# Modulated transformer block: two FFNs around a state-space and convolution mixer

A Trainium2 kernel in Tile, and a series of changes to it. Each change is traced through the code, then its result is given.

The kernel runs a feed-forward block, a mixer of a state-space scan (`s5_pair`) and a gated convolution (`conv`), and a second feed-forward block, with scales and gates from `ada_*`. In the feed-forward and projection products each float32 operand is split into a high and a low part, multiplied as three matmuls in one PSUM bank, and the large products of `g_lat` and `d_lat` are formed as seven block products each. Generators are interleaved by hand: `step` advances a background `fill` inside the main loops. Tiles come from tagged pools, among them twelve `t2` slots in SBUF and eight one-bank `ps` slots in PSUM, and dependencies between engines are derived from the order of accesses in the code.

## The inputs

The reference program's inputs, by name, type and shape:

~~~text
x: float32 [1, 1024, 1024]
c: float32 [1, 1024]
ctx: float32 [1, 256, 1024]
c_ctx: float32 [1024]
w_ada: float32 [1, 1024, 9216]
b_ada: float32 [1, 9216]
ffn1_g_pre: float32 [1, 1024]
ffn1_g_post: float32 [1, 1024]
ffn1_w_gu: float32 [1, 1024, 5632]
ffn1_w_down: float32 [1, 2816, 1024]
mix_g_pre: float32 [1, 1024]
mix_g_post: float32 [1, 1024]
w_in: float32 [1, 1024, 2048]
conv_w: float32 [1, 3, 512]
ssm_lam_re: float32 [1, 2, 32, 64]
ssm_lam_im: float32 [1, 2, 32, 64]
ssm_log_dt: float32 [1, 2, 32]
ssm_b_re: float32 [1, 2, 32, 64, 16]
ssm_b_im: float32 [1, 2, 32, 64, 16]
ssm_c_re: float32 [1, 2, 32, 16, 64]
ssm_c_im: float32 [1, 2, 32, 16, 64]
ssm_d: float32 [1, 512]
w_glu: float32 [1, 512, 512]
b_glu: float32 [1, 512]
w_out: float32 [1, 1024, 1024]
ffn2_g_pre: float32 [1, 1024]
ffn2_g_post: float32 [1, 1024]
ffn2_w_gu: float32 [1, 1024, 5632]
ffn2_w_down: float32 [1, 2816, 1024]
~~~

## The kernel

This version passes the check below. Parts that the changes do not touch are left out, as marked.

~~~python
import itertools
import math
from contextlib import ExitStack, nullcontext
import concourse.bass as bass
import concourse.tile as tile
from concourse import mybir
from concourse.masks import make_identity
F32 = mybir.dt.float32
F32R = mybir.dt.float32r
I32 = mybir.dt.int32
AF = mybir.ActivationFunctionType
OP = mybir.AluOpType
AX = mybir.AxisListType
P = 128
D = 1024
KT = D // P
DFF = 2816
NF = DFF // P
NT = 1024
NC = 256
EPS = 1e-6
G = 32
PAIRS = G // 2
H = 16
T8 = 8
CL = NT // T8
CC = NC // T8
PI = math.pi
BO, CO, EO, FO, TO = 0, 512, 1024, 1536, 1664
PW = 1920
class Lane:
    def __init__(self, tc, engine):
        self.tc = tc
        self.engine = engine
        self.on = False
        self.prev = None
    def __getattr__(self, name):
        f = getattr(self.engine, name)
        def call(*a, **kw):
            with self.tc.issue_after(self.prev) if self.on and self.prev else nullcontext():
                r = f(*a, **kw)
            self.prev = r.ins
            return r
        return call
class Lanes:
    def __init__(self, tc):
        nc = tc.nc
        for name in ("tensor", "vector", "scalar", "gpsimd", "sync"):
            setattr(self, name, Lane(tc, getattr(nc, name)))
    def order(self, on, *names):
        for name in names:
            getattr(self, name).on = on
class Kernel:
# ... lines 54 to 65 left out
    def nm(self, base):
        self.n += 1
        return f"{base}_{self.n}"
    def pool(self, name, bufs=1, **kw):
        return self.es.enter_context(self.tc.tile_pool(name=name, bufs=bufs, **kw))
    def t(self, pool, shape, tag, dt=F32, bufs=None):
        kw = {} if bufs is None else {"bufs": bufs}
        return pool.tile(shape, dt, tag=tag, name=self.nm(tag), **kw)
    def ring(self, tiles):
        self.tfree = list(tiles)
        self.tall = list(tiles)
    def ta(self):
        return self.tfree.pop(0)
    def td_(self, *tiles):
        self.tfree.extend(t for t in tiles if any(t is o for o in self.tall))
    def wr(self):
        w = self.wrs.pop(0)
        self.wrs.append(w)
        return w
    def z(self, shape=None, dt=F32):
        return self.t(self.zp, shape or [P, NT], "z", dt=dt)
    def t2(self, shape=None, dt=F32):
        return self.t(self.tp, shape or [P, 512], "t2", dt=dt, bufs=12)
    def wt(self, shape, dt=F32R):
        return self.t(self.wp, shape, "w", dt=dt)
    def ps(self):
        return self.psum.tile([P, 512], F32, tag="ps", name=self.nm("ps"))
    def step(self, n=1):
        if self.fill is None:
            return
        anchor = self.anchor
        with ExitStack() as es:
            es.enter_context(self.tc.high_priority(offset=-self.lag))
            for ins in self.floor:
                es.enter_context(self.tc.issue_after(ins))
            if self.pace:
                es.enter_context(self.tc.issue_after(anchor))
            for _ in range(n):
                if self.fill is not None:
                    try:
                        next(self.fill)
                    except StopIteration:
                        self.fill = None
        self.anchor = anchor
    def drain(self):
        while self.fill is not None:
            self.step()
    def load(self, dst, src):
        self.anchor = self.nc.sync.dma_start(dst, src).ins
    def paced(self, dst, src):
        with self.tc.issue_after(self.anchor):
            self.load(dst, src)
    def store(self, dst, src):
        self.nc.scalar.dma_start(dst, src)
    def tr(self, dst, src, n):
        self.nc.tensor.transpose(dst, src, self.ident[:n, :n])
    def split(self, hi, lo, src, e=None):
        self.nc.scalar.activation(hi, src, AF.Copy)
        self.last = (e or self.nc.vector).tensor_tensor(lo, src, hi.bitcast(F32), OP.subtract).ins
    def mul(self, o, a, b, e=None):
        (e or self.nc.vector).tensor_tensor(o, a, b, OP.mult)
    def add(self, o, a, b, e=None):
        (e or self.nc.vector).tensor_tensor(o, a, b, OP.add)
    def sub(self, o, a, b, e=None):
        (e or self.nc.vector).tensor_tensor(o, a, b, OP.subtract)
    def ts(self, o, a, s1, s2=None, op0=OP.mult, op1=OP.add):
        if s2 is None:
            self.nc.vector.tensor_scalar(o, a, s1, None, op0=op0)
        else:
            self.nc.vector.tensor_scalar(o, a, s1, s2, op0=op0, op1=op1)
    def stt(self, o, a, s, b, op0, op1):
        self.nc.vector.scalar_tensor_tensor(o, a, s, b, op0=op0, op1=op1)
    def setup(self):
        nc, i = self.nc, self.i
        self.cp = self.pool("cp")
        self.dr = self.pool("dr", space=bass.MemoryType.DRAM)
        self.psum = self.pool("psum", bufs=8, space=bass.MemoryType.PSUM)
# ... lines 143 to 149 left out
        dr = self.dr
        self.x1d = self.t(dr, [T8, CL, D], "x1d")
        self.x2d = self.t(dr, [T8, CL, D], "x2d")
        self.rowd = [self.t(dr, [KT, P], f"rowd{k}") for k in range(4)]
        self.pd = self.t(dr, [PAIRS, P, TO], "pd")
# ... lines 155 to 157 left out
        self.td = self.t(dr, [P, G, P], "td")
        self.ud = self.t(dr, [G * H, T8, CL], "ud")
        self.ucd = self.t(dr, [G * H, T8, CC], "ucd")
        self.yd = self.t(dr, [T8, H, G, CL], "yd")
        self.zd = [self.t(dr, [P, NT], f"zd{k}") for k in range(4)]
        self.t2d = [self.t(dr, [P, 512], f"t2d{k}") for k in range(NF // 2)]
        self.scd = [self.t(dr, [P, 4 * NC], f"scd{k}") for k in range(6)]
        self.sd = [[self.t(dr, [P, NT], f"sd{n}_{k}") for k in range(NF)] for n in range(2)]
        cp = self.cp
        rows = self.t2([16, P])
        self.load(rows[0:8, :], i["c"][0].rearrange("(k p) -> k p", p=P))
        self.load(rows[8:16, :], i["c_ctx"].rearrange("(k p) -> k p", p=P))
        self.ident = self.t(cp, [P, P], "ident")
        make_identity(self.tc.nc, self.ident)
        srow = self.t2([16, P])
        nc.scalar.activation(srow, rows, AF.Silu)
        pt = self.ps()
        self.tr(pt[:, :16], srow, 16)
        self.scol = self.t(cp, [P, 16], "scol")
        nc.vector.tensor_copy(self.scol, pt[:, :16])
        self.ones = self.t(cp, [P, 1], "ones")
        nc.gpsimd.memset(self.ones, 1.0)
        self.modc = {}
    def selector(self):
        nc, cp = self.nc, self.cp
        red = self.t(cp, [P, 32], "red")
        nc.vector.tensor_reduce(
            red, self.ident.rearrange("p (a j) -> p j a", j=32), axis=AX.X, op=OP.add
        )
        self.sel = self.t(cp, [P, P], "sel")
        for a in range(4):
            nc.vector.tensor_copy(self.sel[:, 32 * a : 32 * a + 32], red)
    def consts(self):
        nc, i, cp = self.nc, self.i, self.cp
        self.cols = self.t(cp, [P, 140], "cols")
        ra = self.t2([96, P])
        rb = self.t2([44, P])
        r = lambda a: a.rearrange("(k p) -> k p", p=P)
        self.load(ra[0:72, :], r(i["b_ada"][0]))
        yield
        for k, n in enumerate(("ffn1_g_pre", "mix_g_pre", "ffn2_g_pre")):
            self.load(ra[72 + 8 * k : 80 + 8 * k, :], r(i[n][0]))
# ... lines 200 to 217 left out
        self.bglu = cols[:, 136:140]
        self.hbglu = self.t(cp, [P, 4], "hbglu")
        self.ts(self.hbglu, self.bglu, 0.5)
        yield
    def ada_load(self, mod, kt, w):
        self.load(w, self.i["w_ada"][0, kt * P : (kt + 1) * P, mod * D : (mod + 1) * D])
        return w
    def ada_acc(self, acc, w, kt, cond):
        s = self.scol[:, 8 * cond + kt : 8 * cond + kt + 1]
        if kt == 0:
            self.ts(acc, w, s)
        else:
            self.stt(acc, w, s, acc, OP.mult, OP.add)
    def ada_col(self, acc, mod, cond):
        nc = self.nc
        tmp = self.ta()
        nc.vector.transpose(tmp, acc)
        red = self.t(self.cp, [P, 32], f"red{mod}_{cond}")
        nc.vector.tensor_reduce(
            red, tmp.rearrange("p (b j) -> p b j", j=32), axis=AX.X, op=OP.add
        )
        self.td_(tmp)
        yield
        pt = self.ps()
        nc.tensor.matmul(pt[:, :32], self.sel, red, start=True, stop=True)
        col = self.t(self.cp, [P, KT], f"mod{mod}_{cond}")
        for q in range(4):
            r = slice(32 * q, 32 * q + 32)
            self.add(
                col[r, :],
# ... lines 248 to 252 left out
    def ada_scale(self, mod, cond, k):
        col = self.modc[mod, cond]
        self.stt(col, col, 1.0, self.gpre(k), OP.add, OP.mult)
# ... lines 256 to 265 left out
    def gate_tile(self, slot):
        g = self.t(self.tp, [P, D], "gate", bufs=1)
        self.load(
            g, self.rowd[slot].rearrange("k p -> (k p)").partition_broadcast(P)
        )
        return g
# ... lines 272 to 310 left out
    def first_acc(self, mod, acc):
        for kt in range(KT):
            self.ada_acc(acc, self.ws[mod, kt // 2][:, kt % 2, :], kt, 0)
            yield
    def first_sum(self, mod, acc, pt):
        for k in range(4):
            c = 4 * mod + k
            self.nc.tensor.matmul(
                pt[:, c : c + 1], acc[:, k * P : (k + 1) * P], self.ones, start=True, stop=True
            )
    def first_cols(self, half, pt):
        sl = slice(4 * half, 4 * half + 4)
        b2 = self.cols[:, 0:16].rearrange("p (m k) -> p m k", m=2)
        self.add(self.mt[:, :, sl], pt[:, :8].rearrange("p (m k) -> p m k", m=2), b2[:, :, sl])
        self.stt(self.mt[:, 1, sl], self.mt[:, 1, sl], 1.0, self.gpre(0)[:, sl], OP.add, OP.mult)
# ... lines 326 to 355 left out
    def square(self, ss, k, x):
        junk = self.t2([P, D], dt=mybir.dt.bfloat16)
        self.nc.scalar.activation(junk, x, AF.Square, accum_out=ss[:, k : k + 1])
    def squares(self, xs):
        ss = self.t(self.sm, [P, 4], "ss")
        for k, x in enumerate(xs):
            self.square(ss, k, x)
        return ss[:, : len(xs)]
    def prenorm(self, *a):
        for _ in self.prenorm_g(*a):
            pass
    def normer(self, xs, ss, a, b):
        self.scale(xs, self.rsq(ss))
        return self.blocks(xs, a, b)
    def scale(self, xs, r, e=None):
        for k, x in enumerate(xs):
            if e is None:
                self.ts(x, x, r[:, k : k + 1])
            else:
                e.activation(x, x, AF.Copy, scale=r[:, k : k + 1])
# ... lines 376 to 378 left out
        def mm(kt):
            pt = self.ps()
            for k, xt in enumerate(xs):
                self.tr(pt[:, k * P : (k + 1) * P], xt[:, kt * P : (kt + 1) * P], P)
            return pt
        def one(kt, h, pt=None):
            pt = pt or mm(kt)
            nc.scalar.activation(
                h, pt[:, : n * P], AF.Identity, scale=a[:, kt : kt + 1], bias=b[:, kt : kt + 1]
            )
# ... lines 389 to 411 left out
    def hop(self, x):
        o = self.z([P, 2, 512], dt=F32R)
        self.split(o[:, 0], o[:, 1], x)
        return o
# ... lines 416 to 462 left out
    def postnorm(self, *a):
        for _ in self.postnorm_g(*a):
            pass
    def load_block(self, dst, src):
        if isinstance(src, list):
            for k, s in enumerate(src):
                self.load(dst[32 * k : 32 * k + 32, :], s)
        else:
            self.load(dst, src)
    def wcols(self, w, c0, e=None):
        raw = self.wr().rearrange("p (k n) -> p k n", n=P)
        self.load(raw, w[:, c0 : c0 + P].rearrange("(k p) n -> p k n", p=P))
        hi, lo = self.wt([P, KT, P]), self.wt([P, KT, P])
        self.split(hi, lo, raw, e)
        return hi, lo
# ... lines 478 to 484 left out
    def proj(self, pt, w, hi, lo, nk=KT):
        nc = self.nc
        for kt in range(nk):
# ... lines 488 to 490 left out
            nc.tensor.matmul(pt, wl, hi(kt), start=False, stop=kt == nk - 1)
    def wop(self, x):
        o = self.wt([P, 2, 512])
        self.split(o[:, 0], o[:, 1], x)
        return o
    def g_lat(self, wgu, hb, sd, fills, early, late, held):
        nc = self.nc
        tmp, wops, bank, sums, out = {}, {}, {}, {}, {}
        A = {1: "g", 2: "g", 3: "gu", 4: "u", 5: "u", 6: "gu", 7: "gu"}
# ... lines 500 to 506 left out
        for f in range(ne, last):
            for m in (1, 5, 6, 2, 7):
                seq.append((f, m))
                if m in (1, 5) and rest:
                    seq.append(rest.pop(0))
            rest = [(f, 4), (f, 3)]
# ... lines 513 to 519 left out
        for f in range(last, NF):
            for m in (5, 6, 3, 7):
                seq.append((f, m))
                if m == 6 and rest:
                    seq.append(rest.pop(0))
            rest = [(f, 4)]
# ... lines 526 to 529 left out
        for n, keys in enumerate(need):
# ... lines 531 to 533 left out
            for key in keys:
                if key not in slots:
                    dist = lambda q: next((p for p in range(n, end) if slots[q] in need[p]), end)
                    q = max(range(4), key=lambda q: (dist(q), -used[q]))
# ... lines 538 to 541 left out
        def fetch(n, most=len(loads)):
            while most and at[0] < len(loads) and (n is None or loads[at[0]][3] <= n) and loads[at[0]][2] < done:
                (f, side), q, _, _ = loads[at[0]]
                r = self.wrs[q].rearrange("p (k n) -> p k n", n=P)
# ... lines 546 to 550 left out
        def prep(f, m):
            v = {
                side + str(q): raws[f, side][:, 4 * q : 4 * q + 4, :].rearrange("p k n -> p (k n)")
                for side in A[m] for q in range(2)
            }
            if m in (1, 2, 4):
                x = v[{1: "g0", 2: "g1", 4: "u1"}[m]]
            elif m == 7:
                x = self.t2()
                self.sub(x, v["g0"], v["u0"])
            else:
                x = sums.get(f)
                if x is None:
                    x = sums[f] = self.t2()
                    self.add(x, v["u0"], v["u1"])
                    have = 5
                else:
                    have = at_sum[f]
                if m in (6, 3) and have == 5:
                    self.sub(x, x, v["g0"])
                    have = 6
                if m == 3:
                    self.sub(x, v["g1"], x)
                    have = 3
                at_sum[f] = have
                if m == 3 or f < ne:
                    sums.pop(f)
            wops[f, m] = self.wop(x)
        at_sum = {}
        def prod(f, m):
            w = wops.pop((f, m))
            chain = "X" if m in (6, 7, 4) or m == 1 and not apart(f) else "Y" if m in (5, 3) and not apart(f) else None
            first = (f, chain) not in bank
            pt = self.ps() if first else bank[f, chain]
            if chain:
                bank[f, chain] = pt
            on = dict(skip_group_check=not first)
            for k in range(4):
                wh, wl = w[:, 0, k * P : (k + 1) * P], w[:, 1, k * P : (k + 1) * P]
                h, l = hb[m][k][:, 0], hb[m][k][:, 1]
                nc.tensor.matmul(pt, wh, h, start=first and k == 0, stop=False, **on)
                nc.tensor.matmul(pt, wh, l, start=False, stop=False, **on)
                nc.tensor.matmul(pt, wl, h, start=False, stop=k == 3, **on)
            def new(c):
                tmp[f, c] = held[f][c] if c in held.get(f, ()) else self.t2()
                return tmp[f, c]
            def copy(c):
                nc.scalar.activation(new(c), pt, AF.Copy)
            def silu(t):
                nc.scalar.activation(t, t, AF.Silu)
            if m == 1:
                copy(1)
            elif m == 2:
                t = new(2) if apart(f) else tmp[f, 1]
                self.add(t, tmp[f, 1], pt)
                silu(t)
                tmp[f, "g"] = t
            elif m == 5:
                if apart(f):
                    self.add(new(5), tmp[f, 1], pt)
                else:
                    copy(5)
            elif apart(f) and m in (6, 3):
                other = tmp.get((f, 3))
                self.add(other if other is not None else new(3), tmp[f, 5] if other is None else other, pt)
            elif m == 6:
                copy(3)
            elif m == 3:
                self.add(tmp[f, 3], tmp[f, 3], pt)
            elif m == 7:
                self.add(tmp[f, 5], tmp[f, 5], pt)
            else:
                if f not in out:
                    out[f] = self.z()
                y = pt
                if apart(f):
                    y = tmp[f, 1]
                    self.add(y, y, pt)
                self.mul(out[f][:, :512], tmp[f, "g"], y)
            left[f].discard(m)
            if m in (3, 6, 7) and not left[f] & {3, 6, 7}:
                if f not in out:
                    out[f] = self.z()
                silu(tmp[f, 3])
                self.mul(out[f][:, 512:], tmp[f, 3], tmp[f, 5])
            if not left[f]:
                if f in held:
                    self.td_(*held[f][0])
                self.load(sd[f], out[f])
        left = {f: set(range(1, 8)) for f in range(NF)}
        look, done = 4, 0
        def prepare(n, eager=True):
            nonlocal done
            while done < min(n, len(seq)):
# ... lines 645 to 647 left out
                if eager:
                    fetch(None)
        def step(n):
            prod(*seq[n])
        count = itertools.count()
        def g_prod(look, limit):
            n = next(count)
            prepare(max(n + 1, min(n + look + 1, limit)), self.eager)
            step(n)
        self.g_prod = g_prod
        self.g_prep = lambda: prepare(done + 1, self.eager)
        self.g_fetch = lambda: fetch(None, 1)
        yield
        for n in range(next(count), len(seq)):
            prepare(n + look + 1)
            if n == tail:
                self.drain()
                self.fill = self.side
            if seq[n][1] in (3, 4, 6):
                self.step(fills)
            step(n)
    def s_fetch(self, sd, st, m, k):
        if m in (1, 2):
            j = k + NF // 2 * (m - 1)
            st[j] = self.z()
            self.paced(st[j][:, :512], sd[j][:, :512])
        if m == 2:
            for j in (k, NF // 2 + k):
                self.paced(st[j][:, 512:], sd[j][:, 512:])
    def d_lat(self, wd, sd, st, gate, xsrcs, dsts, ys, side=None, pre=None):
        nc = self.nc
        NH = NF // 2
        first = len(st)
        def aop(m, k):
            v = lambda i, j: st[NH * j + k][:, 512 * i : 512 * i + 512]
            a11 = v(0, 0)
            if m in (2, 3):
                a12 = v(0, 1)
            if m in (2, 5):
                a21 = v(1, 0)
            if m in (2, 6, 5, 4):
                a22 = v(1, 1)
            if m == 6:
                x = self.t2()
                self.sub(x, a22, a11)
            elif m == 5:
                x = a21
                self.add(x, a21, a22)
            else:
                x = a12 if m in (2, 3) else a22 if m == 4 else a11
            o = self.wop(x)
            if m == 2:
                self.sub(a11, a11, a21)
                x = self.t2()
                self.sub(x, a22, a11)
                self.sub(a12, a12, x)
            return o
        def bop(m, k):
            sp = {
                1: ((0, 0),), 2: ((1, 0),), 6: ((1, 1), (0, 1), (0, 0)), 5: ((0, 1), (0, 0)), 3: ((1, 1),),
                7: ((1, 1), (0, 1)), 4: ((1, 0),),
            }[m]
            v = []
            for n, (j, c) in enumerate(sp):
                if n % 2 == 0:
                    raw = self.wr().rearrange("p (k n) -> p k n", n=512)
                r0 = (NH * j + k) * P
                self.load(raw[:, n % 2], wd[r0 : r0 + P, 512 * c : 512 * c + 512])
                v.append(raw[:, n % 2])
            x = v[0]
            if m == 4:
                self.load(raw[:, 1], self.t2d[k])
                self.sub(x, x, raw[:, 1])
            elif len(v) > 1:
                x = self.t2()
                self.sub(x, v[0], v[1])
                if m == 6:
                    self.add(x, x, v[2])
                    self.load(self.t2d[k], x)
            return self.wop(x)
        def mm(k, tb, acc, a, b, fresh):
            on = dict(skip_group_check=not fresh)
            ah, al = a[:, 0, tb * P : tb * P + P], a[:, 1, tb * P : tb * P + P]
            nc.tensor.matmul(acc[tb], ah, b[:, 0], start=fresh and k == 0, stop=False, **on)
            nc.tensor.matmul(acc[tb], ah, b[:, 1], start=False, stop=False, **on)
            nc.tensor.matmul(acc[tb], al, b[:, 0], start=False, stop=k == NH - 1, **on)
        order = (1, 2, 6, 5, 3, 7, 4)
        seq = [(m, k) for m in order for k in range(NH)]
        ops = {}
        done = [0, first]
        def prep(n):
            while done[1] < min(len(seq), n + 4):
                self.s_fetch(sd, st, *seq[done[1]])
                done[1] += 1
            while done[0] < min(len(seq), n + 1):
                p = seq[done[0]]
                ops[p] = aop(*p), bop(*p)
                done[0] += 1
        def prod(m, acc, fresh=True, tail=0):
            held = []
            for k in range(NH):
                self.step({2: 0, 5: 0, 3: 0, 4: S6}.get(m, 1))
                prep(seq.index((m, k)) + 2)
                a, b = ops.pop((m, k))
                if k < NH - tail:
                    for tb in range(4):
                        mm(k, tb, acc, a, b, fresh)
                else:
                    held.append((k, a, b))
            self.nc.order(True, "tensor")
            for tb in range(4):
                for k, a, b in held:
                    mm(k, tb, acc, a, b, fresh)
            self.nc.order(False, "tensor")
        lo, hi = slice(0, 512), slice(512, 1024)
        new = lambda: [self.ps() for _ in range(4)]
        ss = self.t(self.sm, [P, 2, 8], "dss")
        def square(q, t, x=None):
            junk = self.t2([P, 512], dt=mybir.dt.bfloat16)
            x = ys[t][:, 512 * q : 512 * q + 512] if x is None else x
            nc.scalar.activation(junk, x, AF.Square, accum_out=ss[:, q, t : t + 1])
        def gated(q, t, x=None):
            sl = slice(512 * q, 512 * q + 512)
            self.mul(ys[t][:, sl], ys[t][:, sl] if x is None else x, gate[:, sl])
        def final(t0, n):
# ... lines 773 to 781 left out
        def first_half():
            for t in range(4):
                square(1, t)
                gated(1, t)
                if t % 2:
                    yield
            yield from final(0, 4)
            residual(4)
            if side is not None:
                yield from side
        xr = {}
        def residual(t0):
            for t in range(t0, t0 + 4):
                xr[t] = self.ta()
                self.load(xr[t], xsrcs[t])
        x = new()
        prod(1, x)
        ya = [self.z() for _ in range(4)]
        c11 = [y[:, lo] for y in ya]
        c12 = [y[:, hi] for y in ya]
        for t in range(4):
            nc.scalar.activation(c11[t], x[t], AF.Copy)
        a = new()
        prod(2, a)
        for t in range(4):
            self.add(c11[t], c11[t], a[t])
        ys.extend(ya)
        prod(6, x, False)
        for t in range(4):
            nc.scalar.activation(c12[t], x[t], AF.Copy)
            square(0, t)
            gated(0, t)
        self.drain()
        yb = [self.z() for _ in range(4)]
        ys.extend(yb)
        c21 = [y[:, lo] for y in yb]
        c22 = [y[:, hi] for y in yb]
        a = new()
        prod(5, a)
        for t in range(4):
            nc.scalar.activation(c22[t], a[t], AF.Copy)
        prod(3, a, False)
        for t in range(4):
            self.add(c12[t], c12[t], a[t])
        residual(0)
        self.fill, self.lag, self.pace = first_half(), 0, False
        prod(7, x, False)
        for t in range(4):
            self.add(c22[t], c22[t], x[t])
            square(1, 4 + t)
            gated(1, 4 + t)
        prod(4, x, False, TAIL)
        if pre is not None:
            next(pre)
        def last(t):
            square(0, 4 + t, x[t])
            gated(0, 4 + t, x[t])
        t0 = 0
        last(0)
        for n in ENDS:
            for t in range(t0 + (t0 == 0), min(4, t0 + n + 1)):
                if t > t0 or t0 == 0:
                    last(t)
# ... lines 845 to 847 left out
    def g_ctx(self, wgu, hi, lo, fills):
        cols = lambda f: [self.wcols(wgu, f * P + q * DFF) for q in range(2)]
        nxt = cols(0)
        for f in range(NF):
            ws = nxt
            if f + 1 < NF:
                nxt = cols(f + 1)
            self.step(fills)
            if f % 4 == 0:
                s = self.z([P, 4, NC])
# ... lines 858 to 866 left out
    def d_ctx(self, wd, ys, fills, look=2):
# ... lines 868 to 875 left out
        def prep(n):
            while len(ops) < min(n, NF):
                k = len(ops)
                w = self.wrows(wd, k * P)
                ss = self.t2([P, 2, NC], dt=F32R)
                self.split(ss[:, 0], ss[:, 1], sget(k))
                ops.append((w, ss))
# ... lines 883 to 885 left out
        for k in range(NF):
            prep(k + look)
            self.step(fills)
            w, ss = ops[k]
            for tb in range(2):
                sh, sl = ss[:, 0, tb * P : tb * P + P], ss[:, 1, tb * P : tb * P + P]
                for l, r, a, b in ((sh, w[0], True, False), (sh, w[1], False, False), (sl, w[0], False, True)):
                    for q in range(2):
                        nc.tensor.matmul(
                            acc[tb][q], l, r[:, q * 512 : q * 512 + 512],
                            start=a and k == 0, stop=b and k == NF - 1,
                        )
        for tb in range(2):
            nc.scalar.activation(ys[tb][:, :512], acc[tb][0], AF.Copy)
            nc.vector.tensor_copy(ys[tb][:, 512:], acc[tb][1])
    def expm(self, x, e, em1, A):
# ... lines 902 to 949 left out
        def A(n):
            v = arena[:, used[0] : used[0] + n]
            used[0] += n
            assert used[0] <= D
            return v
# ... lines 955 to 1140 left out
    def s5_prep(self):
# ... lines 1142 to 1170 left out
        def power(w, r, gs):
            return pw[:, w, r, :, gs].rearrange("p t a -> p a t").unsqueeze(3).to_broadcast(shp)
# ... lines 1173 to 1220 left out
        for t in range(T8):
            r = slice(t * H, t * H + H)
            self.load(self.td[r], self.gd[:, :, 7 - t : 15 - t].rearrange("h g l k -> h g (l k)"))
            if t % TY == TY - 1:
                yield
        for o in range(4):
            gs = slice(8 * o, 8 * o + 8)
            mr, mi, xt = slot(shp), slot(shp), slot(shp)
            prb, pib = power(1, 0, gs), power(1, 1, gs)
            cr_ = ct[:, 0, gs, :].unsqueeze(2).to_broadcast(shp)
            ci_ = ct[:, 1, gs, :].unsqueeze(2).to_broadcast(shp)
            e = pl if o % 2 else None
            self.mul(mr, cr_, prb, e)
            self.mul(xt, ci_, pib, e)
# ... lines 1235 to 1237 left out
            self.mul(xt, cr_, pib, e)
            self.sub(mi, mi, xt, e)
            for r, m in ((0, mr), (1, mi)):
                c0 = CO + 256 * r
# ... lines 1242 to 1245 left out
    def u_ctx(self, hi, lo):
        for j in range(4):
# ... lines 1248 to 1250 left out
            u = self.t2()[:, :NC]
            self.nc.scalar.activation(u, pt[:, :NC], AF.Copy)
            self.load(self.ucd[j * P : (j + 1) * P].rearrange("p t c -> p (t c)"), u)
    def u_lat(self, hi, lo, b, u):
        nc = self.nc
        win = self.i["w_in"][0]
        ws = [self.wcols(win, 1536 + P * (2 * b + j), nc.gpsimd if PU else None) for j in range(2)]
        us = [self.ta() for _ in range(2)]
        for h in range(2):
            cs = slice(512 * h, 512 * h + 512)
            for j in range(2):
                pt = self.ps()
                self.proj(pt, ws[j], lambda k: hi(k, h), lambda k: lo(k, h))
                self.nc.scalar.activation(us[j][:, cs], pt, AF.Copy)
                yield
        for j in range(2):
# ... lines 1267 to 1269 left out
        for m in (2 * b, 2 * b + 1):
            src = self.ud[m * P : m * P + P].rearrange("(g h) t c -> t h g c", h=H)
            for t in range(T8):
                self.load(u[t * H : t * H + H, 8 * m : 8 * m + 8, :CL], src[t])
        yield
    def s5_pair(self, a, u, yps):
        nc, pl = self.nc, self.nc.gpsimd
        fw, bw = slice(0, 64), slice(64, 128)
        pa, pb = self.z([P, EO]), self.z([P, EO])
        self.load(pa, self.pd[a, :, :EO])
# ... lines 1280 to 1282 left out
        )
        yield
        us = [u[:, 2 * a + q, :] for q in range(2)]
        bm = lambda q, r: pa[:, BO + 256 * r + P * q : BO + 256 * r + P * q + P]
        tab = lambda o, n: pb[:, o - EO : o - EO + 2 * n].rearrange("p (q c) -> p q c", q=2)
        bt = [self.ps()[:, : 2 * (CL + CC)].rearrange("p (r c) -> p r c", r=2) for _ in range(2)]
        for q in range(2):
            for r in range(2):
                nc.tensor.matmul(bt[q][:, r, :], bm(q, r), us[q], start=True, stop=True)
        hs = self.t2([P, 2, 2, 2, CC])
        shp = [P, 2, CC]
        for r in range(2):
            for q in range(2):
                self.mul(
                    hs[:, r, q], bt[q][:, :, CL:], tab(FO + 64 * r, CC)[:, q].unsqueeze(1).to_broadcast(shp)
                )
        self.sub(hs[:, 0, :, 0], hs[:, 0, :, 0], hs[:, 1, :, 1])
        self.add(hs[:, 0, :, 1], hs[:, 0, :, 1], hs[:, 1, :, 0])
        w = self.t2([P, 2, 2, CL])
        for r, c in ((fw, 0), (bw, CL - 1)):
            nc.vector.tensor_reduce(w[r, :, :, c : c + 1], hs[r, 0], axis=AX.X, op=OP.add)
        shp = [P, 2, 2, CL]
        er, ei = (tab(EO + 256 * r, CL) for r in range(2))
        p1, p2 = self.t2(shp), self.t2(shp)
        for q in range(2):
            for p, e in ((p1, er), (p2, ei)):
                self.mul(p[:, q], bt[q][:, :, :CL], e[:, q].unsqueeze(1).to_broadcast([P, 2, CL]))
        er, ei = (e.unsqueeze(2).to_broadcast(shp) for e in (er, ei))
        self.add(p1[:, :, 0], p1[:, :, 0], p2[:, :, 1])
        self.sub(p1[:, :, 1], p1[:, :, 1], p2[:, :, 0])
        n = CL - 1
        for q in range(2):
            for r in range(2):
                for d, z, o, c in ((fw, slice(0, n), slice(1, CL), 0), (bw, slice(n, 0, -1), slice(n - 1, None, -1), n)):
                    r8 = self.r8[d, 2 * a + q : 2 * a + q + 1].to_broadcast([64, n])
                    nc.vector.tensor_tensor_scan(
                        w[d, q, r, o], r8, p1[d, q, r, z], w[d, q, r, c : c + 1], op0=OP.mult, op1=OP.add
                    )
        q1 = self.t2(shp)
        self.mul(q1, w, er, pl)
        self.mul(w, w, ei, pl)
        self.sub(q1[:, :, 0], q1[:, :, 0], w[:, :, 1], pl)
        self.add(q1[:, :, 1], q1[:, :, 1], w[:, :, 0], pl)
        yield
        if not yps:
            yps.extend(self.ps() for _ in range(2))
        for q in range(2):
            o = yps[q][:, (a % 4) * CL : (a % 4) * CL + CL]
            t0 = TO - EO + P * q
            nc.tensor.matmul(o, pb[:, t0 : t0 + P], us[q][:, :CL], start=True, stop=False)
            for r in range(2):
                c0 = CO + 256 * r + P * q
                nc.tensor.matmul(o, pa[:, c0 : c0 + P], q1[:, q, r, :], start=False, stop=r == 1)
        yield
    def s5_out(self, j, yps, dst=None):
        nc = self.nc
        ye = self.z([P, 4, 2, CL])
        for q in range(2):
            nc.scalar.activation(ye[:, :, q, :], yps[q].rearrange("p (a c) -> p a c", c=CL), AF.Copy)
        ydf = self.yd.rearrange("t h g c -> (t h) g c")
        self.load(ydf[:, 8 * j : 8 * j + 8, :], ye.rearrange("p a q c -> p (a q) c"))
# ... lines 1344 to 1350 left out
        self.stt(y, u, self.ssmd(j), y, OP.mult, OP.add)
        nc.scalar.activation(u, y, AF.Square, scale=math.sqrt(0.044715))
        self.stt(u, u, 1.0, y, OP.add, OP.mult)
        nc.scalar.activation(u, u, AF.Tanh, scale=math.sqrt(2.0 / PI))
        self.stt(y, u, 1.0, y, OP.add, OP.mult)
        self.td_(u)
# ... lines 1357 to 1360 left out
    def conv(self, hi, lo, yc):
# ... lines 1362 to 1365 left out
        for p, c0 in enumerate(seq):
# ... lines 1367 to 1371 left out
            for h in range(2):
                cs = slice(512 * h, 512 * h + 512)
                pt = self.ps()
                self.proj(pt, w, lambda k: hi(k, h), lambda k: lo(k, h))
                if h == 0 and p + 1 < len(seq):
                    nxt = self.wcols(win, seq[p + 1], nc.gpsimd if PC[p % len(PC)] else None)
                if n == 0:
                    nc.scalar.activation(cv[:, cs], pt, AF.Copy)
                else:
                    t = cv if n == 1 else o
                    if n == 2 and V0[j] or n == 1 and V1[j]:
                        h_ = self.t2()
                        nc.scalar.activation(h_, pt, AF.Copy)
                        self.mul(t[:, cs], t[:, cs], h_, nc.gpsimd)
                    else:
                        self.mul(t[:, cs], t[:, cs], pt)
                if n == 1 and h == 1:
                    self.taps(j, cv, o)
                yield
    def taps(self, j, cv, o):
        w0, w1, w2 = (self.convw(w, j) for w in range(3))
        self.nc.scalar.activation(o, cv, AF.Copy, scale=w1)
        if j < 2:
            self.stt(o[:, CL:], cv[:, : NT - CL], w0, o[:, CL:], OP.mult, OP.add)
            self.stt(o[:, : NT - CL], cv[:, CL:], w2, o[:, : NT - CL], OP.mult, OP.add)
            first = lambda v: v[:, 0:CL].rearrange("p (r k) -> p r k", k=8)
            last = lambda v: v[:, NT - CL : NT].rearrange("p (r k) -> p r k", k=8)
            self.stt(first(o)[:, :, 1:], last(cv)[:, :, :7], w0, first(o)[:, :, 1:], OP.mult, OP.add)
            self.stt(last(o)[:, :, :7], first(cv)[:, :, 1:], w2, last(o)[:, :, :7], OP.mult, OP.add)
        else:
            ov = o.rearrange("p (t c) -> p t c", t=T8)
# ... lines 1403 to 1447 left out
    def run(self):
# ... lines 1449 to 1473 left out
        def more_loads():
            yield from loads
            for k in range(4):
                self.load(xt2[k], xs[4 + k])
                yield
        more = more_loads()
        self.eager = False
        def eager():
            self.eager = True
# ... lines 1483 to 1545 left out
        def gates1():
            yield from self.ada_gate(2, 1, 0, True, 0)
            yield from self.ada_gate(2, 0, 0, True, 1)
        def scales4():
            self.ada_scale(4, 1, 1)
            self.ada_scale(4, 0, 1)
# ... lines 1552 to 1565 left out
        def side():
            ct = [self.z() for _ in range(2)]
            for b in range(2):
                self.load_block(ct[b], cblk(b))
            hc.extend(self.z([P, 4, NC], dt=F32R) for _ in range(4))
            yield from self.prenorm_g(ct, self.modc[1, 1], self.modc[0, 1], chi, clo, 3)
# ... lines 1572 to 1578 left out
        def prep():
            s5 = self.s5_prep()
            for _ in range(SF[0]):
                next(s5)
                yield
            for k in range(NF // 2):
                self.s_fetch(self.sd[0], st, 1, k)
                yield
                if k >= SF[1]:
                    next(s5, None)
            yield from s5
# ... lines 1590 to 1607 left out
        def mix_in(b, wait):
            hm.extend(self.z([P, 2, 512], dt=F32R) for _ in range(8))
            yield from self.prenorm_g(
                ys[4 * b : 4 * b + 4], self.modc[4, 0], self.modc[3, 0], lambda k: mhi(k, b), lambda k: mlo(k, b), wait
            )
# ... lines 1613 to 1620 left out
        def rest():
            yield from tail
            yield from mix_in(1, W1)
# ... lines 1624 to 1631 left out
        def ctx_in():
            yield from self.postnorm_g(yx, gate, [cblk(0), cblk(1)], None)
            yield from self.prenorm_g(yx, self.modc[4, 1], self.modc[3, 1], chi2, clo2, 1)
# ... lines 1635 to 1689 left out
        def zsplit(h):
            zs = [self.z([P, 2, 512], dt=F32R) for _ in range(4)]
            for k in range(4):
                self.split(zs[k][:, 0], zs[k][:, 1], z[k][:, 512 * h : 512 * h + 512])
            return zs
# ... lines 1695 to 1707 left out
        def ssplit(k, ss, sl):
            nc.scalar.activation(ss[:, 0], z[k][:, sl], AF.Copy, scale=0.25)
            self.stt(ss[:, 1], z[k][:, sl], 0.25, ss[:, 0].bitcast(F32), OP.mult, OP.subtract)
# ... lines 1711 to 1720 left out
        def spl(g):
            ss = [self.t2([P, 2, 256], dt=F32R) for _ in range(4)]
            for k in range(4):
                ssplit(k, ss[k], slice(256 * g, 256 * g + 256))
            return ss
# ... lines 1726 to 1779 left out
        for _ in range(4):
            self.g_prod(4, 99)
        act = dict(h=lambda: next(h), p=lambda: self.g_prod(4, 99))
        for c in S2:
            act[c]()
# ... lines 1785 to 1788 left out
        def fill3():
            for _ in range(FW3):
                yield
            yield from self.ada_mods([(8, (0,), lambda: self.ada_gate(8, 0, 2, True, 3))])
        def side3():
            for k in range(4):
                self.s_fetch(self.sd[1], st, 1, k)
                yield
        self.fill = fill3()
        self.side = side3()
        for _ in ffn:
            pass
        self.drain()
        gate = self.gate_tile(3)
        for _ in self.d_lat(
            i["ffn2_w_down"][0], self.sd[1], st, gate, [self.x2d[t] for t in range(T8)], [os_[t] for t in range(T8)], []
        ):
            pass
PP = PH = PU = 0
PC = (0, 1, 0, 0, 1, 0, 1, 1, 0, 1, 1, 1)
FIVE = 4
S0 = 'lffllfllflllllll'
S1 = 'wahhaahaahafPpaaqwhafpahpwhwhhwqqqqqqqqqqqqpqqqqPeePhhhPhhhhehPhhpewwhhhPPPphPwhhehPh'
S2 = 'hhhhhhhhhhhhpphhppppphp'
X2A = (0, 2)
FW3 = 18
V0 = (1, 1, 0, 0)
V1 = (0, 0, 0, 0)
UNITS = (5, 0, 0, 2, 0, 0, 1, 1, 2, 0, 2, 1, 1, 0, 3, 1, 0, 0, 6)
EARLY = 4
A1 = 2
A2 = 0
E2 = 1
SF = (15, 1)
TY = 4
FC = 2
DW = 0
FW = 34
FN = 3
UN2 = 3
EARLY2 = 4
TAIL = 3
ENDS = (1, 1, 2)
DF = 1
SQ = 2
W0 = 1
W1 = 1
S6 = 1
G0 = ('vector',)
G1 = ()
TC_KW = dict(schedule_with_timeline_sim=True)
_INS = [
    "x", "c", "ctx", "c_ctx", "w_ada", "b_ada",
    "ffn1_g_pre", "ffn1_g_post", "ffn1_w_gu", "ffn1_w_down",
    "mix_g_pre", "mix_g_post", "w_in", "conv_w",
# ... lines 1844 to 1847 left out
def body(tc, *args):
    ins = dict(zip(_INS, args))
    with ExitStack() as es:
        Kernel(tc, es, ins, args[len(_INS)]).run()
def kernel(**inputs):
# ... lines 1853 to 1857 left out
    for name in _INS:
        a = np.ascontiguousarray(inputs[name])
        arrays[f"in_{name}"] = a
        args.append(
            nc.dram_tensor(f"in_{name}", a.shape, mybir.dt.from_np(a.dtype), kind="ExternalInput").ap()
        )
    args.append(nc.dram_tensor("out_0", (1, NT, D), F32, kind="ExternalOutput").ap())
# ... lines 1865 to 1869 left out
~~~

## The check

Each version is built for the chip and then run in the instruction-level simulator with its race detector on. The run must end, and the outputs must be finite and agree with the reference within bounds. A version can fail by a data race (a PSUM bank conflict among them), a semaphore race, a deadlock, NaN or inf, wrong values, a read of memory that it has not written, or a refusal by the build. The simulator fills memory that was never written with NaN and refuses most reads of bytes that still belong to an earlier tile. Tile gives a tile its slot at its first write; tiles of one tag take their slots in the order in which the code first writes them, while other ready work may be reordered; a deadlock over slots is found when the kernel is built.

## Change 1, to the kernel above

~~~diff
--- before.py
+++ after.py
@@ -178,6 +178,9 @@
         self.ones = self.t(cp, [P, 1], "ones")
         nc.gpsimd.memset(self.ones, 1.0)
         self.modc = {}
+        self.mask = self.t(cp, [P, 2 * CL + 3], "mask")
+        nc.gpsimd.memset(self.mask, 1.0)
+        nc.gpsimd.memset(self.mask[:, :: CL + 1], 0.0)
     def selector(self):
         nc, cp = self.nc, self.cp
         red = self.t(cp, [P, 32], "red")
@@ -1298,31 +1301,37 @@
                 )
         self.sub(hs[:, 0, :, 0], hs[:, 0, :, 0], hs[:, 1, :, 1])
         self.add(hs[:, 0, :, 1], hs[:, 0, :, 1], hs[:, 1, :, 0])
-        w = self.t2([P, 2, 2, CL])
-        for r, c in ((fw, 0), (bw, CL - 1)):
-            nc.vector.tensor_reduce(w[r, :, :, c : c + 1], hs[r, 0], axis=AX.X, op=OP.add)
+        n = CL + 1
+        pp, w, co = self.t2([P, SW]), self.t2([P, SW]), self.t2([P, SW])
+        for q in range(2):
+            nc.scalar.activation(
+                co[:, 2 * n * q : 2 * n * (q + 1) + q], self.mask[:, : 2 * n + q], AF.Copy,
+                scale=self.r8[:, 2 * a + q : 2 * a + q + 1],
+            )
+        seg = lambda v, c: v[:, c : c + 4 * n].rearrange("p (q r c) -> p q r c", q=2, r=2)
+        for d, c in ((fw, 0), (bw, n)):
+            nc.vector.tensor_reduce(seg(pp, 0 if c == 0 else 1)[d, :, :, c - (c > 0) : c + (c == 0)], hs[d, 0], axis=AX.X, op=OP.add)
         shp = [P, 2, 2, CL]
         er, ei = (tab(EO + 256 * r, CL) for r in range(2))
-        p1, p2 = self.t2(shp), self.t2(shp)
+        p1, p2 = seg(pp, 0)[:, :, :, 1:], self.t2(shp)
         for q in range(2):
             for p, e in ((p1, er), (p2, ei)):
                 self.mul(p[:, q], bt[q][:, :, :CL], e[:, q].unsqueeze(1).to_broadcast([P, 2, CL]))
         er, ei = (e.unsqueeze(2).to_broadcast(shp) for e in (er, ei))
         self.add(p1[:, :, 0], p1[:, :, 0], p2[:, :, 1])
         self.sub(p1[:, :, 1], p1[:, :, 1], p2[:, :, 0])
-        n = CL - 1
-        for q in range(2):
-            for r in range(2):
-                for d, z, o, c in ((fw, slice(0, n), slice(1, CL), 0), (bw, slice(n, 0, -1), slice(n - 1, None, -1), n)):
-                    r8 = self.r8[d, 2 * a + q : 2 * a + q + 1].to_broadcast([64, n])
-                    nc.vector.tensor_tensor_scan(
-                        w[d, q, r, o], r8, p1[d, q, r, z], w[d, q, r, c : c + 1], op0=OP.mult, op1=OP.add
-                    )
-        q1 = self.t2(shp)
-        self.mul(q1, w, er, pl)
-        self.mul(w, w, ei, pl)
-        self.sub(q1[:, :, 0], q1[:, :, 0], w[:, :, 1], pl)
-        self.add(q1[:, :, 1], q1[:, :, 1], w[:, :, 0], pl)
+        nc.vector.tensor_tensor_scan(
+            w[fw, 1 : 4 * n], co[fw, : 4 * n - 1], pp[fw, : 4 * n - 1], 0.0, op0=OP.mult, op1=OP.add
+        )
+        nc.vector.tensor_tensor_scan(
+            w[bw, 4 * n - 1 : 0 : -1], co[bw, 4 * n : 1 : -1], pp[bw, 4 * n : 1 : -1], 0.0, op0=OP.mult, op1=OP.add
+        )
+        w = seg(w, 1)[:, :, :, :CL]
+        q1, q2 = self.t2(shp), p2
+        self.mul(q1, w, er)
+        self.mul(q2, w, ei)
+        self.sub(q1[:, :, 0], q1[:, :, 0], q2[:, :, 1])
+        self.add(q1[:, :, 1], q1[:, :, 1], q2[:, :, 0])
         yield
         if not yps:
             yps.extend(self.ps() for _ in range(2))
@@ -1805,14 +1814,15 @@
         ):
             pass
 PP = PH = PU = 0
-PC = (0, 1, 0, 0, 1, 0, 1, 1, 0, 1, 1, 1)
+PC = (0,)
 FIVE = 4
+SW = 520
 S0 = 'lffllfllflllllll'
 S1 = 'wahhaahaahafPpaaqwhafpahpwhwhhwqqqqqqqqqqqqpqqqqPeePhhhPhhhhehPhhpewwhhhPPPphPwhhehPh'
 S2 = 'hhhhhhhhhhhhpphhppppphp'
 X2A = (0, 2)
 FW3 = 18
-V0 = (1, 1, 0, 0)
+V0 = (0, 0, 0, 0)
 V1 = (0, 0, 0, 0)
 UNITS = (5, 0, 0, 2, 0, 0, 1, 1, 2, 0, 2, 1, 1, 0, 3, 1, 0, 0, 6)
 EARLY = 4
~~~

The change replaces the eight scans of `s5_pair` with one per direction over four joined segments, using a `mask`-built `co`, and moves work off `gpsimd`. Two things are to be checked: whether the zeros of `co` fall on the seed columns of `pp` in both directions, and whether every element of `pp`, `co` and `w` that is read has been written in that tile.

`n` is 129. `self.mask[:, :: CL + 1]` zeroes columns 0, 129 and 258 of a 259-column mask. The copy for `q` = 0 fills `co` columns 0 to 257 and the copy for `q` = 1 fills 258 to 516, so `co` is zero at 0, 129, 258, 387 and 516 and holds that `q`'s decay between. The forward reduce puts seeds in `pp` at 0, 129, 258 and 387; the backward one uses the last column of each `seg(pp, 1)` segment, which is 129, 258, 387 and 516. Going up from 0 or down from 516, every seed meets a zero, so each segment restarts there.

`p1` fills columns 129s+1 to 129s+128 and leaves the seeds alone, so `pp` is written at 0 to 515 on `fw` and 1 to 516 on `bw`. The scans read `pp` and `co` at 0 to 514 and at 516 down to 2.

Both scans write `w` at 1 to 515. The view `seg(w, 1)[:, :, :, :CL]` reads 129s+1 to 129s+128, ending at 515, so every element read was written.

Verdict: it passes the check.

Result: the version passed the check.

## Change 2, on top of change 1

~~~diff
--- before.py
+++ after.py
@@ -1814,7 +1814,7 @@
         ):
             pass
 PP = PH = PU = 0
-PC = (0,)
+PC = (0, 1, 0, 0, 1, 0, 1, 1, 0, 1, 1, 1)
 FIVE = 4
 SW = 520
 S0 = 'lffllfllflllllll'
@@ -1822,7 +1822,7 @@
 S2 = 'hhhhhhhhhhhhpphhppppphp'
 X2A = (0, 2)
 FW3 = 18
-V0 = (0, 0, 0, 0)
+V0 = (1, 1, 0, 0)
 V1 = (0, 0, 0, 0)
 UNITS = (5, 0, 0, 2, 0, 0, 1, 1, 2, 0, 2, 1, 1, 0, 3, 1, 0, 0, 6)
 EARLY = 4
~~~

The change restores the earlier `PC` and `V0`, so that some `wcols` splits and some `conv` multiplies run on `gpsimd` again. Two things are to be checked: whether the `h_` tiles can get `t2` slots in code order beside the tiles of `s5_pair`, and whether every operand of the `gpsimd` operations lies in SBUF and is written before it is read.

In `conv`, `h_ = self.t2()`, the copy of `pt` into it and the `nc.gpsimd` multiply that reads it stand together with no `yield` between, so `h_` has no reader left when another generator runs. `s5_pair` writes `hs`, `co`, `pp`, `p2`, `w` and `q1` between two yields. Only `q1` is read after the second, by matmuls that need no `t2` slot. At the first write of `h_` a pair thus keeps one slot open; at its own peak (`co`, `pp`, `p2`, `w`) `h_` keeps none. The tag has 12, and neither side waits for a later tile of the other.

The Trainium skill's page on PSUM bars GpSimd and DMA from it and gives it eight banks. The eight `ps` tiles of 2 KiB fill them all, so `o` and `h_` are in SBUF; ScalarE reads `pt`. `taps` writes all of `o` in its first activation, at `n == 1`.

In `wcols`, `raw` is a DMA target, and `hi` and `lo` are matmul operands, all therefore in SBUF. The load and the ScalarE copy precede the subtraction in code, and tracked dependencies hold it back.

Verdict: it passes the check.

Result: the version passed the check.

## Change 3, to the kernel above

~~~diff
--- before.py
+++ after.py
@@ -681,27 +681,23 @@
         def aop(m, k):
             v = lambda i, j: st[NH * j + k][:, 512 * i : 512 * i + 512]
             a11 = v(0, 0)
-            if m in (2, 3):
+            if m in (2, 6, 3):
                 a12 = v(0, 1)
-            if m in (2, 5):
+            if m in (6, 5):
                 a21 = v(1, 0)
-            if m in (2, 6, 5, 4):
+            if m in (6, 5, 4):
                 a22 = v(1, 1)
             if m == 6:
+                self.sub(a11, a11, a21)
                 x = self.t2()
                 self.sub(x, a22, a11)
+                self.sub(a12, a12, x)
             elif m == 5:
                 x = a21
                 self.add(x, a21, a22)
             else:
                 x = a12 if m in (2, 3) else a22 if m == 4 else a11
-            o = self.wop(x)
-            if m == 2:
-                self.sub(a11, a11, a21)
-                x = self.t2()
-                self.sub(x, a22, a11)
-                self.sub(a12, a12, x)
-            return o
+            return self.wop(x)
         def bop(m, k):
             sp = {
                 1: ((0, 0),), 2: ((1, 0),), 6: ((1, 1), (0, 1), (0, 0)), 5: ((0, 1), (0, 0)), 3: ((1, 1),),
~~~

The change moves the in-place updates of `a11` and `a12` in `aop` from the `m == 2` call to the `m == 6` call. Two things are to be checked: whether each product still reads the version of `a11`, `a12` and `a21` that it needs under `order`, and whether `x` keeps its value in its `t2` slot until `wop` has read it.

`prep` calls `aop` once per entry of `seq`, in order, so for one `k` the calls come at positions k (`m` 1), 11+k (2), 22+k (6), 33+k (5), 44+k (3), 55+k (7) and 66+k (4). Calls 1 and 2 take the loaded `a11` and `a12`. Call 6 then sets `a11` to `a11 - a21`, forms `x` as `a22 - a11`, and subtracts `x` from `a12`. Call 5 overwrites `a21` only afterwards, calls 3 and 7 take the updated `a12` and `a11`, and no call writes `a22`. No call for that `k` lies between 2 and 6, so every product gets the version it needs. The halves that call 6 reads were fetched by `s_fetch` for positions k (`a11`) and 11+k (the other three), and the write to `a12` follows the tracked reads of call 2's `wop`.

`x` is one `t2` tile with one writer and three readers: the subtraction into `a12`, and the copy and the subtraction inside `split`. Its slot is released only after all its accessors, so a later `t2` tile cannot enter it earlier. Those readers need nothing from later `t2` tiles.

Verdict: it passes the check.

Result: the version passed the check.
